# A change to a kernel

A Trainium2 kernel in raw Bass. Each change is traced through the code before it is run; then its result is given, and at the end why.

## The inputs

From the reference program:

~~~python
D_MODEL = 1024
BATCH = 1
SEQ = 1024
DEPTH = 2
GLA_HEADS = 4
GLA_DK = 64
GLA_DV = 128
GLA_GATE_RANK = 16
GLA_TAU = 16.0
GLA_CHUNK = 64
MLA_HEADS = 4
MLA_NOPE = 128
MLA_ROPE = 64
MLA_V = 128
MLA_Q_RANK = 256
MLA_KV_RANK = 128
ROPE_THETA = 10000.0
ATTN_BLOCK = 128
D_GLA = GLA_HEADS * GLA_DV
D_MLA = MLA_HEADS * MLA_V
D_MIX = D_GLA + D_MLA
D_FF = 4 * D_MODEL
N_MOD = 6
RMS_EPS = 1e-6
IN_SIZES = (GLA_HEADS * GLA_DK, GLA_HEADS * GLA_DK, D_GLA, D_GLA, GLA_GATE_RANK,
            MLA_Q_RANK, MLA_KV_RANK, MLA_ROPE)
D_IN = sum(IN_SIZES)
DEPTH_2 = 1
CHUNK = 64
EPS = 1e-6
D_MIX_2 = D_MODEL
HEAD_DIM = 64
A_WIDTH = 3 * D_MIX_2 // 8
A_HEADS = A_WIDTH // HEAD_DIM
A_BLOCK = 128
B_WIDTH = 3 * D_MIX_2 // 8
B_HEADS = B_WIDTH // HEAD_DIM
CONV_WIDTH = 4
LRU_C = 8.0
C_WIDTH = D_MIX_2 - A_WIDTH - B_WIDTH
C_GROUP_DIM = 16
C_GROUPS = C_WIDTH // C_GROUP_DIM
C_STATE = 64
OFF_A_U = 0
OFF_A_V = OFF_A_U + A_WIDTH
OFF_B_X = OFF_A_V + A_WIDTH
N_GROUPS = 4
TOP_K = 2
def setup_inputs(seed=0):
    out = dict(first_inputs(seed))
    for name, value in second_inputs(seed + 1).items():
        if name != "x":
            out[name + "_2"] = value
    return out
def setup_inputs(seed=0):
    import zlib
    import numpy as np
    out = dict(_drawn_inputs(seed))
    spreads = {}
    factors = {'gla_out_norm': 5.075,
     'q_a_norm': 8.0,
     'kv_a_norm': 7.131,
     'q_norm_nope': 8.0,
     'k_norm_nope': 8.0,
     'q_norm_rope': 8.0,
     'k_norm_rope': 8.0,
     'norm_mix_g_2': 4.18,
     'a_v_norm_g_2': 8.0,
     'a_spatial_b_2': 8.0,
     'b_conv_b_2': 4.822,
     'b_rg_b_2': 8.0,
     'b_ig_b_2': 8.0,
     'c_a_re_2': 8.0,
     'c_glu_b_2': 8.0,
     'mix_out_norm_g_2': 5.119,
     'norm_ffn_g_2': 4.619,
     'router_group_b_2': 7.712,
     'router_expert_b_2': 23.343,
     'final_norm_g_2': 8.302}
    for name, (base, spread) in spreads.items():
        noise = np.random.default_rng([zlib.crc32(name.encode()), seed]).standard_normal(out[name].shape)
        drawn = base * np.exp(spread * noise) if base else spread * noise
        out[name] = jnp.asarray(drawn.astype(out[name].dtype))
    for name, factor in factors.items():
        out[name] = (out[name] * factor).astype(out[name].dtype)
    return out
~~~

## The kernel

This version passes the check below. Parts that the changes do not touch are left out, as marked.

~~~python
import numpy as np
import concourse.bass as bass
from concourse import mybir
ALU = mybir.AluOpType
ACT = mybir.ActivationFunctionType
AX = mybir.AxisListType
F32 = mybir.dt.float32
F32R = mybir.dt.float32r
I32 = mybir.dt.int32
P = 128
class Loop:
    def __init__(self, name, reg, trips, per_trip):
        self.name, self.reg, self.trips, self.per_trip = name, reg, trips, per_trip
class Count:
    def __init__(self, owner, const, terms):
        self.owner, self.const, self.terms = owner, const, terms
class Counter:
    def __init__(self, prog, name):
        self.prog, self.name = prog, name
        self.sem = prog.nc.alloc_semaphore(name)
        self.const, self.terms, self.starts = 0, (), []
        prog.counters.append(self)
    def step(self, amount):
        self.const += amount
        return Count(self, self.const, self.terms)
    def now(self):
        return Count(self, self.const, self.terms)
    def enter(self, loop):
        per = self.prog.known.get((loop.name, self.name), 0)
        loop.per_trip[self.name] = per
        self.starts.append((self.const, self.terms))
        self.terms = self.terms + ((loop, per),)
    def leave(self, loop):
        const, terms = self.starts.pop()
        per = self.const - const
        self.prog.found[(loop.name, self.name)] = per
        self.const, self.terms = const + loop.trips * per, terms
class Engine:
    def __init__(self, prog, name, api):
        self.prog, self.api = prog, api
        self.count = Counter(prog, f"{name}_steps")
        self.last, self.seen, self.held = None, {}, False
        self.idle = prog.nc.alloc_semaphore(f"{name}_idle")
    def wait(self, *counts):
        for c in counts:
            if c is None:
                continue
            if isinstance(c, (list, tuple)):
                self.wait(*c)
                continue
            const, terms = self.prog.in_trip(c)
            key = (c.owner.name, tuple((l.name, p) for l, p in terms))
            if self.seen.get(key, -1) >= const:
                continue
            self.seen[key] = const
            if self.count.name == "sp_steps":
                self.settle()
            value = const
            for loop, per in terms:
                if per:
                    value, self.held = loop.reg * per + value, True
            self.api.wait_ge(c.owner.sem, value)
    def settle(self):
        if self.held:
            self.api.sem_inc(self.idle, 1)
        self.held = False
    def issue(self, instruction, *args, alone=False, **kw):
        if alone or any(type(a).__name__ == "AP" and a.regs_read for a in (*args, *kw.values())):
            self.settle()
        self.held = False
        return instruction(*args, **kw)
    def run(self, instruction, *args, after=(), **kw):
        self.wait(*after)
        self.issue(instruction, *args, **kw).then_inc(self.count.sem, 1)
        self.last = self.count.step(1)
        return self.last
    def then(self, instruction, *args, after=(), **kw):
        return self.run(instruction, *args, after=(self.last, *after), **kw)
    def quiet(self, instruction, *args, after=(), **kw):
        self.wait(*after)
        self.issue(instruction, *args, **kw)
class Channel:
    def __init__(self, prog, name):
        self.count = Counter(prog, name)
    def start(self, eng, out, in_, after=(), **kw):
        eng.wait(*after)
        if any(a.regs_read for a in (out, in_)):
            eng.settle()
        eng.held = False
        eng.api.dma_start(out, in_, **kw).then_inc(self.count.sem, 16)
        return self.count.step(16)
    def gather(self, eng, out, table, index, after=()):
        eng.wait(*after)
        eng.settle()
        eng.api.indirect_dma_start(out=out, out_offset=None, in_=table,
                                   in_offset=bass.IndirectOffsetOnAxis(ap=index, axis=0)).then_inc(self.count.sem, 16)
        return self.count.step(16)
    def scatter(self, eng, table, index, in_, after=()):
        eng.wait(*after)
        eng.settle()
        eng.api.indirect_dma_start(out=table, out_offset=bass.IndirectOffsetOnAxis(ap=index, axis=0), in_=in_,
                                   in_offset=None).then_inc(self.count.sem, 16)
        return self.count.step(16)
class Slot:
    def __init__(self, ring, n, ap, channel=None):
        self.ring, self.n, self.ap, self.channel = ring, n, ap, channel
        self.free, self.taken, self.held = [], False, False
    def release(self, *counts):
        self.free, self.held = list(counts), False
class Ring:
    def __init__(self, prog, name, aps, channels=None):
        self.prog, self.name, self.next = prog, name, 0
        self.slots = [Slot(self, n, ap, channels[n] if channels else None) for n, ap in enumerate(aps)]
        prog.rings.append(self)
    def take(self):
        slot = self.slots[self.next % len(self.slots)]
        self.next += 1
        assert not slot.held, f"{self.name}{slot.n} is taken before it is released"
        slot.taken = slot.held = True
        return slot
    def align(self, n):
        self.next = -(-self.next // n) * n
class Prog:
    def __init__(self, nc, known):
        self.nc, self.known, self.found = nc, known, {}
        self.counters, self.rings, self.loops = [], [], []
        self.pe = Engine(self, "pe", nc.tensor)
        self.act = Engine(self, "act", nc.scalar)
        self.dve = Engine(self, "dve", nc.vector)
        self.pool = Engine(self, "pool", nc.gpsimd)
        self.sp = Engine(self, "sp", nc.sync)
        self.engines = [self.pe, self.act, self.dve, self.pool, self.sp]
    def mark(self, name, *counts):
        self.found[("mark", name)] = [(c.owner.name, self.in_trip(c)[0]) for c in counts if c is not None]
    def in_trip(self, c):
        const, terms = c.const, []
        for loop, per in c.terms:
            if loop in self.loops:
                terms.append((loop, per))
            else:
                const += (loop.trips - 1) * self.found[(loop.name, c.owner.name)]
        return const, terms
    def before(self, name):
        out = []
        by_name = {c.name: c for c in self.counters}
        for owner, const in self.known.get(("mark", name), []):
            c = by_name[owner]
            loop = self.loops[-1]
            assert c.terms and c.terms[-1][0] is loop
            assert const - loop.per_trip[owner] > 0, (name, owner, const, loop.per_trip[owner])
            out.append(Count(c, const - loop.per_trip[owner], c.terms))
        return out
    def loop(self, name, trips):
        return _Body(self, name, trips)
    def join(self, *channels):
        engines = (self.pe, self.act, self.dve, self.pool)
        ends = [e.last for e in engines]
        for e in engines:
            e.wait(*ends, *[c.count.now() for c in channels])
class _Body:
    def __init__(self, prog, name, trips):
        self.prog, self.name, self.trips = prog, name, trips
# ... lines 163 to 187 left out
    def __exit__(self, *exc):
        if exc[0] is not None:
            return False
        p = self.prog
        for ring, outer in zip(p.rings, self.outer):
            ring.align(len(ring.slots))
            for s, (free, taken) in zip(ring.slots, outer):
                if s.taken:
                    p.mark(f"{self.name}:{ring.name}{s.n}", *s.free)
# ... lines 197 to 202 left out
        for c in p.counters:
            c.leave(self.loop)
        for e, seen in zip(p.engines, self.saved):
            e.seen = seen
            e.last = e.count.now()
        return False
AW, AH, HD = 384, 6, 64
BW, BC = 384, 3
CW, CG, CGD, CS = 256, 16, 16, 64
LRU_C = 8.0
NG, EPG = 4, 4
NE = NG * EPG
D_EXP = 512
TOP = 2
NB = 1024 * TOP // 128 + NE
NROWS = NB * 128
LOGITS = NG + NE
SCRATCH_2 = {"hn": (1024, 1024), "row_tok": (NROWS + 2 * 128, 1), "ys": (NROWS, 1024)}
INT_SCRATCH = ("row_tok",)
CHANNELS_2 = ("x2_in small2 small3 w_a_in b_in c_in lam_in w_out2_in hn_out tok_clear tok_out idx0_in idx1_in rows0_in rows1_in "
              "ys0_out ys1_out y1_in y2_in out0 w_route_in").split()
def second(k):
    spatial_gating(k)
    features_by_time(k)
    recurrence(k)
    state_space(k)
    output_and_route(k)
    placement(k)
    experts(k)
    combine(k)
def Areas2(k):
    A = Area(k.arena)
    k.yT = A.take(KC, S)
    k.hT2 = A.take(KC, S)
    return A
def spatial_gating(k):
    g, nc, d = k.g, k.g.nc, k.dram
    dve, act, pe, pool, v, s, gp = g.dve, g.act, g.pe, g.pool, nc.vector, nc.scalar, nc.gpsimd
    A = Areas2(k)
    w_a = A.take(KC, 2 * AW)
# ... lines 243 to 249 left out
    C = k.cols
# ... lines 251 to 280 left out
    act.wait(cols)
    stored = k.channel("x_out").count.now()
    st = k.stat
    with g.loop("tiles2", NT) as t:
# ... lines 285 to 295 left out
        g.mark("xn2_read", tt)
        cp = pool.run(gp.tensor_copy, k.hT2[:, :, bass.ds(t * P, P)], hT, after=[e])
        bu = k.bank()
        m = k.product(bu.ap[:, 0:AW], [(hT[:, c, :], w_a[:, c, 0:AW]) for c in range(KC)], after=[e])
# ... lines 300 to 329 left out
def features_by_time(k):
    g, nc, d = k.g, k.g.nc, k.dram
    dve, act, pe, v, s = g.dve, g.act, g.pe, nc.vector, nc.scalar
    A = Areas2(k)
# ... lines 334 to 339 left out
    for piece in range(4):
        slot, view, came = k.load_weights(wi[:, :, 2 * AW + piece * 256:2 * AW + (piece + 1) * 256], (KC, 256))
        pe.wait(came)
        for blk in range(2):
            c = 2 * piece + blk
            for half in range(2):
                cols = slice(half * 512, (half + 1) * 512)
                bank = k.bank()
                m = k.product(bank.ap, [(view[:, kc, blk * P:(blk + 1) * P], k.hT2[:, kc, cols]) for kc in range(KC)])
                if c < BC:
                    e = dve.run(v.tensor_copy, k.xpad[:, c, 3 + half * 512:3 + (half + 1) * 512], bank.ap, after=[m])
# ... lines 351 to 357 left out
def recurrence(k):
    g, nc, d = k.g, k.g.nc, k.dram
    dve, act, pe, pool, v, s, gp = g.dve, g.act, g.pe, g.pool, nc.vector, nc.scalar, nc.gpsimd
    A = Area(k.arena)
    A.skip(KC * S)
# ... lines 363 to 367 left out
    C = k.cols
    neg = k.stat[:, 0:12]
    z = pool.run(gp.memset, wr, 0.0)
    for n, name in enumerate(("b_rg_w_2", "b_ig_w_2")):
        for a in range(2):
# ... lines 373 to 401 left out
    dve.run(v.tensor_tensor, i_, i_, h, ALU.mult, after=[e])
    dve.then(v.tensor_tensor, i_, i_, th, ALU.mult, after=[e2])
# ... lines 404 to 407 left out
def state_space(k):
    g, nc, d = k.g, k.g.nc, k.dram
    dve, act, pe, pool, v, s, gp = g.dve, g.act, g.pe, g.pool, nc.vector, nc.scalar, nc.gpsimd
    A = Area(k.arena)
    A.skip(KC * S)
# ... lines 413 to 425 left out
    pw = A.take(2, 12)
    ar, ai, ldt, mag, th, cr, ci, nr, fr, fi, q1, q2 = (lam[:, n, :] for n in range(12))
    ch = k.channel("lam_in")
    for dst, name in ((ar, "c_a_re_2"), (ai, "c_a_im_2")):
# ... lines 430 to 435 left out
    dve.run(v.tensor_tensor, mag, ar, ldt, ALU.mult, after=[dt])
    a0 = dve.run(v.tensor_tensor, th, ai, ldt, ALU.mult)
    a1 = act.run(s.activation, mag, mag, ACT.Exp, after=[a0])
    s1 = sine(k, ci, th, 0.0, (q1, q2), after=[a0, a1])
    s2 = sine(k, cr, th, np.pi / 2, (q1, q2), after=[s1])
    pr_, pi_ = A.take(11, 8), A.take(11, 8)
    dve.run(v.tensor_copy, pr_[:, 0, :], cr, after=[s2])
    dve.run(v.tensor_copy, pi_[:, 0, :], ci)
    for n in range(10):
        dve.then(v.tensor_tensor, q1, pr_[:, n, :], pr_[:, n, :], ALU.mult)
# ... lines 446 to 449 left out
    dve.then(v.tensor_scalar_add, nr, nr, -1.0)
    ni = dve.run(v.tensor_tensor, th, mag, ci, ALU.mult)
    dve.then(v.tensor_tensor, fr, nr, ar, ALU.mult)
    dve.run(v.tensor_tensor, q1, th, ai, ALU.mult)
# ... lines 454 to 462 left out
    dve.run(v.tensor_tensor, fi, fi, q1, ALU.mult)
    z = pool.run(gp.memset, Bp, 0.0)
    z = pool.run(gp.memset, Cp, 0.0)
    f3 = lambda x: x.rearrange("p (q s) -> p q s", q=2)
    bp_view = Bp.rearrange("p a s (c n) -> p a s c n", n=CGD)
    with g.loop("halves", 2) as q:
        after = [z, *g.before("pads_read")]
# ... lines 470 to 481 left out
        for sg in range(4):
# ... lines 483 to 530 left out
            cs, sn = wide[:, 0, :], wide[:, 1, :]
            p1 = pool.run(gp.tensor_tensor, pr[:, 0, :], gs[:, 0, :], cs, ALU.mult, after=[sc])
            p1 = pool.run(gp.tensor_tensor, pr[:, 1, :], gs[:, 1, :], sn, ALU.mult)
            dve.then(v.tensor_tensor, pr[:, 2, :], gs[:, 0, :], sn, ALU.mult)
            p2 = dve.run(v.tensor_tensor, pr[:, 3, :], gs[:, 1, :], cs, ALU.mult)
# ... lines 536 to 560 left out
def output_and_route(k):
    g, nc, d = k.g, k.g.nc, k.dram
    dve, act, pe, pool, v, s, gp = g.dve, g.act, g.pe, g.pool, nc.vector, nc.scalar, nc.gpsimd
    A = Area(k.arena)
    A.skip(KC * S)
# ... lines 566 to 592 left out
    with g.loop("outs2", NT) as t:
# ... lines 594 to 603 left out
        bn.release(c1)
        r_ = pool.run(gp.tensor_tensor, st[:, 0:2], st[:, 0:2], spread(k.c(K_MINUS_HALF, 1), P, 2), ALU.pow, after=[c1])
        xt = x[:, bass.ds(t, 1), :].rearrange("p a n -> p (a n)")
        pe.wait(cp)
# ... lines 608 to 621 left out
        h_ = dve.run(v.scalar_tensor_tensor, hn, xt, st[:, 3:4], gain, ALU.mult, ALU.mult, after=[r_])
        sent = k.channel("hn_out").start(g.sp, d["hn"][sl, :], hn, after=[h_])
        for half in range(2):
            bank = k.bank()
# ... lines 626 to 640 left out
    def first_max(val, out_max, out_idx, out_hot, tmp):
        dve.then(v.tensor_reduce, out_max, val, AX.X, ALU.max)
        dve.then(v.tensor_tensor, tmp, val, wide(out_max, 4), ALU.is_equal)
        dve.then(v.scalar_tensor_tensor, tmp, tmp, -64.0, iota4, ALU.mult, ALU.add)
        dve.then(v.tensor_reduce, out_idx, tmp, AX.X, ALU.min)
        dve.then(v.tensor_scalar_add, out_idx, out_idx, 64.0)
        dve.then(v.tensor_tensor, out_hot, iota4, wide(out_idx, 4), ALU.is_equal)
# ... lines 648 to 650 left out
    dve.then(v.tensor_reduce, g_sum, t4, AX.X, ALU.add, after=[x4])
# ... lines 652 to 661 left out
    dve.then(v.tensor_scalar_add, den, ex, 1.0, after=[x2])
# ... lines 663 to 680 left out
    for n in range(2):
        dve.then(v.tensor_tensor, multi, hot[:, :, n, :], before_, ALU.mult)
        dve.then(v.tensor_reduce, rank[:, :, n], multi, AX.X, ALU.add)
    g.join(k.channel("hn_out"))
def placement(k):
    g, nc, d = k.g, k.g.nc, k.dram
    dve, act, pe, pool, v, s, gp = g.dve, g.act, g.pe, g.pool, nc.vector, nc.scalar, nc.gpsimd
    A = Area(k.arena)
    pad, end, start = A.take(NE), A.take(NE), A.take(NE)
    big = A.take(NT, 2, NE)
    blk = A.take(NB, NE)
    be = A.take(NB)
    dest = A.take(NT, 2)
    k.dest_i = nc.alloc_sbuf_tensor("dest_i", [P, NT, 2], I32)
    k.be_i = nc.alloc_sbuf_tensor("be_i", [P, NB], I32)
    tok_i = nc.alloc_sbuf_tensor("tok_i", [P, NT], I32)
    zero_i = nc.alloc_sbuf_tensor("zero_i", [P, NB + 2], I32)
    z = dve.run(v.memset, zero_i[:], 0)
    cleared = k.channel("tok_clear").start(g.sp, d["row_tok"].rearrange("(p n) o -> p (n o)", p=P), zero_i[:], after=[z])
    dve.then(v.tensor_scalar, pad, k.cnt, 1.0 / P, (P - 1) / P - 0.5 + 1.0 / 256, ALU.mult, ALU.add)
    dve.then(v.tensor_scalar_add, pad, pad, MAGIC)
# ... lines 702 to 708 left out
    dve.then(v.tensor_copy, k.dest_i[:], dest)
    ti = dve.run(v.tensor_copy, tok_i[:], k.c(K_TOK, NT))
    dve.run(v.tensor_scalar_mul, be, k.c(K_IOTA, NB), float(P))
    dve.then(v.tensor_tensor, blk, spread(end.unsqueeze(1), P, NB, NE), spread(be.unsqueeze(2), P, NB, NE), ALU.is_le)
    dve.then(v.tensor_reduce, be, blk, AX.X, ALU.add)
    dve.then(v.tensor_scalar_min, be, be, float(NE - 1))
    b_ = dve.then(v.tensor_copy, k.be_i[:], be)
    for t in range(NT):
        for n in range(2):
            tab = k.channel("tok_out").scatter(pool, d["row_tok"], k.dest_i[:, t, n:n + 1], tok_i[:, t:t + 1],
                                               after=[cleared, b_, ti])
    k.table = tab
    g.sp.wait(b_)
    pool.wait(tab)
    g.sp.wait(tab)
    g.join()
def experts(k):
    g, nc, d = k.g, k.g.nc, k.dram
    dve, act, pe, pool, v, s, gp = g.dve, g.act, g.pe, g.pool, nc.vector, nc.scalar, nc.gpsimd
    A = Area(k.arena)
    A.skip(2 * KC * S)
    half_matrix = KC * D_EXP // 2
    pieces = [k.arena[:, n * half_matrix:(n + 1) * half_matrix] for n in range(4)] + [A.take(half_matrix) for _ in range(2)]
    ring = Ring(g, "expert_weights", pieces, k.expert_channels)
    high = Ring(g, "expert_high", [k.weights[:, n, :] for n in range(4)])
    xg = [A.take(D) for _ in range(2)]
    x_hi, x_lo = ([k.rounded(A.take(KC, P)) for _ in range(2)] for _ in range(2))
    sg, su = A.take(D_EXP), A.take(D_EXP)
    h_hi, h_lo = (k.rounded(A.take(4, P)) for _ in range(2))
    ys = [A.take(D) for _ in range(2)]
    idx = [nc.alloc_sbuf_tensor(f"idx{n}", [P, 1], I32) for n in range(2)]
    wg, wu, wd = (d[n][0] for n in ("expert_w_gate_2", "expert_w_up_2", "expert_w_down_2"))
    def rows_of(blk, n, after=()):
        ci = k.channel(f"idx{n}_in").start(pool, idx[n][:], d["row_tok"][bass.ds(blk * P, P), :], after=after)
        return k.channel(f"rows{n}_in").gather(pool, xg[n], d["hn"], idx[n][:], after=[ci])
    def turn_rows(n, rows):
        for half in range(2):
            bank = k.bank()
            tt = k.turn([(bank.ap[:, j * P:(j + 1) * P], xg[n][:, (4 * half + j) * P:(4 * half + j + 1) * P]) for j in range(4)],
                        after=rows)
            hi, lo = (x_[n][:, 4 * half:4 * half + 4, :].rearrange("p a n -> p (a n)") for x_ in (x_hi, x_lo))
            e = act.run(s.activation, hi, bank.ap, ACT.Copy, after=[tt])
            e = dve.run(v.tensor_tensor, lo, bank.ap, hi.bitcast(F32), ALU.subtract, after=[e])
            bank.release(e)
        return tt, e
    def halves(w, e, rows):
        src = w[bass.ds(e, 1)].rearrange("o (k p) n -> p (o k) n", p=P)
        n = rows // P // 2
        return [k.load_from(ring, src[:, i * n:(i + 1) * n], (n, half_matrix // n)) for i in range(2)]
    def high_part(piece):
        slot, w, came = piece
        hi = high.take()
        view = k.rounded(hi.ap.rearrange("p (a b) -> p a b", b=w.shape[2]))
        made = act.run(s.activation, view, w, ACT.Copy, after=[came, *hi.free])
        return hi, view, made
    def low_part(eng, api, piece, hi):
        w = piece[1]
        return k.rounded(w), eng.run(api.tensor_tensor, k.rounded(w), w, hi[1].bitcast(F32), ALU.subtract, after=[hi[2]])
    def products(banks, parts, piece, hi, lo, after=()):
        r_hi, r_lo = parts
        n = hi[0][1].shape[1]
        pe.wait(*after)
        for i in range(2):
            pe.wait(hi[i][2])
            for b_, bank in enumerate(banks):
                cols = slice(b_ * 512, (b_ + 1) * 512)
                m = k.product(bank.ap, [(r[:, i * n + c, :], hi[i][1][:, c, cols]) for c in range(n) for r in (r_hi, r_lo)],
                              start=i == 0, stop=False)
            hi[i][0].release(m)
        for i in range(2):
            for b_, bank in enumerate(banks):
                cols = slice(b_ * 512, (b_ + 1) * 512)
                m = k.product(bank.ap, [(r_hi[:, i * n + c, :], lo[i][0][:, c, cols]) for c in range(n)], after=[lo[i][1]],
                              start=False, stop=i == 1)
            piece[i][0].release(m)
        return m
    _, e_ = turn_rows(0, [rows_of(0, 0)])
    pe.wait(e_)
    rows_of(1, 1)
    pe.wait(k.channel("rows1_in").count.now())
    pool.wait(pe.last)
    with g.loop("blocks", NB // 2) as b:
        for n in range(2):
            blk = 2 * b + n
            g.sp.settle()
            e = nc.sync.value_load(k.be_i[0:1, bass.ds(blk, 1)], min_val=0, max_val=NE - 1)
            gate_in, up_in, down_in = halves(wg, e, D), halves(wu, e, D), halves(wd, e, D_EXP)
            gate_hi = [high_part(p) for p in gate_in]
            gate_lo = [low_part(pool, gp, *p) for p in zip(gate_in, gate_hi)]
            rows = rows_of(blk + 2, n, after=g.before("rows0_read") if n == 0 else [rows1_read])
            bg, bu = k.bank(), k.bank()
            m = products([bg], (x_hi[n], x_lo[n]), gate_in, gate_hi, gate_lo, after=g.before(f"turned{n}"))
            up_hi = [high_part(p) for p in up_in]
            up_lo = [low_part(dve, v, *p) for p in zip(up_in, up_hi)]
            sx = act.run(s.activation, sg, bg.ap, ACT.Silu, after=[m])
            bg.release(sx)
            m = products([bu], (x_hi[n], x_lo[n]), up_in, up_hi, up_lo)
            down_hi = [high_part(p) for p in down_in]
            down_lo = [low_part(dve, v, down_in[0], down_hi[0])]
            hx = dve.run(v.tensor_tensor, su, sg, bu.ap, ALU.mult, after=[m, sx])
            bu.release(hx)
            if n == 0:
                tt, e1 = turn_rows(1, g.before("rows1_ready"))
                pe.wait(e1)
                rows1_read, rows0 = tt, rows
            else:
                tt, e1 = turn_rows(0, [rows0])
                g.mark("turned0", e1)
                g.mark("rows1_ready", rows)
                g.mark("rows0_read", tt)
            bank = k.bank()
            tt = k.turn([(bank.ap[:, j * P:(j + 1) * P], su[:, j * P:(j + 1) * P]) for j in range(4)], after=[hx])
            hi, lo = (x_.rearrange("p a n -> p (a n)") for x_ in (h_hi, h_lo))
            e_ = act.run(s.activation, hi, bank.ap, ACT.Copy, after=[tt])
            e_ = dve.run(v.tensor_tensor, lo, bank.ap, hi.bitcast(F32), ALU.subtract, after=[e_])
            bank.release(e_)
            down_lo.append(low_part(dve, v, down_in[1], down_hi[1]))
            banks = [k.bank(), k.bank()]
            m = products(banks, (h_hi, h_lo), down_in, down_hi, down_lo, after=[e_])
            for half, bank in enumerate(banks):
                o = dve.run(v.tensor_copy, ys[n][:, half * 512:(half + 1) * 512], bank.ap, after=[m, *g.before(f"ys{n}_sent")])
                bank.release(o)
            k.channel(f"ys{n}_out").start(g.act, d["ys"][bass.ds(blk * P, P), :], ys[n], after=[o])
            g.mark(f"ys{n}_sent", k.channel(f"ys{n}_out").count.now())
    g.join(k.channel("ys0_out"), k.channel("ys1_out"))
def combine(k):
    g, nc, d = k.g, k.g.nc, k.dram
    dve, act, pe, pool, v, s, gp = g.dve, g.act, g.pe, g.pool, nc.vector, nc.scalar, nc.gpsimd
    A = Area(k.arena)
    y1, y2 = A.take(2, D), A.take(2, D)
    gain, junk = A.take(D), A.take(D)
    A2 = Area(k.arena)
    got = k.channel("small2").start(g.act, gain, d["final_norm_g_2"].partition_broadcast(P))
    st = k.stat
    dve.wait(got)
    for t in range(NT):
        n = t % 2
        xt = k.x2[:, t, :]
        if t >= 2:
            pool.wait(used[t - 2])
        r1 = k.channel("y1_in").gather(pool, y1[:, n, :], d["ys"], k.dest_i[:, t, 0:1])
        r2 = k.channel("y2_in").gather(pool, y2[:, n, :], d["ys"], k.dest_i[:, t, 1:2])
        if t == 0:
            used, queue = [], []
        dve.run(v.scalar_tensor_tensor, xt, y1[:, n, :], k.gates[:, t, 0:1], xt, ALU.mult, ALU.add, after=[r1])
        a = dve.then(v.scalar_tensor_tensor, xt, y2[:, n, :], k.gates[:, t, 1:2], xt, ALU.mult, ALU.add, after=[r2])
        used.append(a)
        q = act.run(s.activation, junk, xt, ACT.Square, accum_out=st[:, 2 * n:2 * n + 1], after=[a])
        r_ = k.rsqrt_mean(st[:, 2 * n + 1:2 * n + 2], st[:, 2 * n:2 * n + 1], D, after=[q])
        o = dve.run(v.scalar_tensor_tensor, xt, xt, st[:, 2 * n + 1:2 * n + 2], gain, ALU.mult, ALU.mult, after=[r_])
        k.channel("out").start(g.sp, d["out"][0, t * P:(t + 1) * P, :], xt, after=[o])
    g.sp.wait(k.channel("out").count.now())
S, D, DEPTH = 1024, 1024, 2
NT, KC = S // P, D // P
GH, DK, DV, GR = 4, 64, 128, 16
MH, NOPE, ROPE, MV, QR, KVR = 4, 128, 64, 128, 256, 128
HALF_ROPE = ROPE // 2
D_FF = 4 * D
D_IN = 2 * GH * DK + 2 * GH * DV + GR + QR + KVR + ROPE
C_Q, C_K = 0, GH * DK
C_V = 2 * GH * DK
C_O = C_V + GH * DV
C_A = C_O + GH * DV
C_M = C_A + GR
EPS = 1e-6
TAU = 16.0
LEVELS = P.bit_length() - 1
MASKED = -1e30
TWO_PI = 2 * np.pi
MAGIC = 1.5 * 2.0 ** 23
K_ID, K_ONE = 0, P
K_LEVEL = 2 * P
K_CAUSAL = K_LEVEL + LEVELS * P
K_BEFORE = K_CAUSAL + P
K_FREQ = K_BEFORE + P
K_IOTA = K_FREQ + HALF_ROPE
K_TOK = K_IOTA + 32
K_MINUS_HALF = K_TOK + NT
K_END = K_MINUS_HALF + 1
# ... lines 888 to 903 left out
ARENA = 38300
HEAD_START = 400
CHANNELS = ("setup_in x_copy bias_in gains_in w_in_in x_in q_out o_out q_in att_out0 att_out1 w_out_in x_all_in mixed_in "
            "x_out out").split() + CHANNELS_2
class Kit:
    def __init__(self, g, dram):
        self.g, self.dram = g, dram
        nc = g.nc
        self.psum = nc.alloc_psum_tensor("psum", [P, 8, 512], F32)
# ... lines 913 to 915 left out
        self.ring = Ring(g, "weights", [self.weights[:, n, :] for n in range(4)],
                         [Channel(g, f"weights{n}_in") for n in range(4)])
        self.const = nc.alloc_sbuf_tensor("const", [P, K_END], F32)
        self.arena = self.memory("arena", ARENA)
        self.scratch = nc.alloc_sbuf_tensor("scratch", [P, 1024], F32)
        self.stat = nc.alloc_sbuf_tensor("stat", [P, 64], F32)
        self.expert_channels = [Channel(g, f"expert{n}_in") for n in range(6)]
        self.channels = {name: Channel(g, name) for name in CHANNELS}
    def memory(self, name, words):
        self.starts[name] = -(-self.g.nc.sbuf_base // 32) * 32
        return self.g.nc.alloc_sbuf_tensor(name, [P, words], F32)
    def rounded(self, view):
        name, words = view.tensor.name, int(np.prod(view.shape[1:]))
        key = (name, view.offset, words)
        if key not in self.twins:
            self.twins[key] = self.g.nc.alloc_sbuf_tensor_at(f"{name}_r{len(self.twins)}", [P, words], F32R,
                                                             offset=self.starts[name] + 4 * view.offset)
        return bass.AP(self.twins[key], 0, ((words, P), *view.ap[1:]))
    def channel(self, name):
        return self.channels[name]
    def c(self, at, n=P):
        return self.const[:, at:at + n]
    def ident(self, n=P):
        return self.const[0:n, K_ID:K_ID + n]
    def load_weights(self, src, shape, extra=()):
        slot = self.ring.take()
        n = int(np.prod(shape))
        view = slot.ap[:, 0:n]
        if len(shape) == 2:
            view = view.rearrange("p (a b) -> p a b", b=shape[1])
        sp = self.g.sp
        sp.wait(*slot.free)
        return slot, view, slot.channel.start(sp, view, src, after=extra)
    def load_wide(self, src, shape):
        self.ring.align(2)
        one, two = self.ring.take(), self.ring.take()
        view = self.weights[:, one.n:one.n + 2, :].rearrange("p a b -> p (a b)").rearrange("p (a b) -> p a b", b=shape[1])
        return (one, two), view, one.channel.start(self.g.sp, view, src, after=[*one.free, *two.free])
    def load_from(self, ring, src, shape):
        slot = ring.take()
        view = slot.ap.rearrange("p (a b) -> p a b", b=shape[1])
        return slot, view, slot.channel.start(self.g.sp, view, src, after=slot.free)
    def bank_after(self, held):
        while self.banks.slots[self.banks.next % 8] in held:
            self.banks.next += 1
        return self.bank()
    def xc_sel(self, q, cols):
        return self.xc_in[:, bass.ds(q, 1), cols].rearrange("p o n -> p (o n)")
    def bank(self):
        slot = self.banks.take()
        self.g.pe.wait(*slot.free)
        return slot
    def bank_pair(self):
        self.banks.align(2)
        pair = [self.bank(), self.bank()]
        return pair, self.psum[:, pair[0].n:pair[0].n + 2, :]
    def release(self, slots, *counts):
        for slot in slots:
            slot.release(*counts)
    def product(self, out, pairs, after=(), start=True, stop=True):
        pe, nc = self.g.pe, self.g.nc
        pe.wait(*after)
        for n, (lhs, rhs) in enumerate(pairs):
            last = n == len(pairs) - 1
            (pe.run if last else pe.quiet)(nc.tensor.matmul, out, lhs, rhs, start=start and n == 0, stop=stop and last)
        return pe.last
    def split_product(self, out, quads, after=()):
        pairs = [p for lh, ll, rh, rl in quads for p in ((lh, rh), (lh, rl), (ll, rh))]
        return self.product(out, pairs, after=after)
    def turn(self, outs_ins, after=()):
        pe, nc = self.g.pe, self.g.nc
        pe.wait(*after)
        for n, (out, in_) in enumerate(outs_ins):
            last = n == len(outs_ins) - 1
            (pe.run if last else pe.quiet)(nc.tensor.transpose, out, in_, self.ident(in_.shape[0]),
                                         alone=in_.shape[0] < P or in_.shape[1] < P)
        return pe.last
    def rsqrt_mean(self, out, total, width, after=()):
        pool, gp = self.g.pool, self.g.nc.gpsimd
        pool.run(gp.tensor_scalar, out, total, 1.0 / width, EPS, ALU.mult, ALU.add, after=after, alone=True)
        return pool.then(gp.tensor_tensor, out, out, spread(self.c(K_MINUS_HALF, 1), P, out.shape[1]), ALU.pow)
    def silu_factor(self, out, in_, after=(), scale=-1.0):
        act, dve, nc = self.g.act, self.g.dve, self.g.nc
        e = act.run(nc.scalar.activation, out, in_, ACT.Exp, scale=scale, after=after)
        dve.run(nc.vector.tensor_scalar_add, out, out, 1.0, after=[e])
        return dve.then(nc.vector.reciprocal, out, out)
def spread(ap, *shape):
    return ap.broadcast_to(list(shape))
def sine(k, out, angle, shift, tmp, after=()):
    dve, v = k.g.dve, k.g.nc.vector
    turns, rest = tmp
    c1 = 6.28125
    c2 = float(np.float32(TWO_PI - c1))
    c3 = float(TWO_PI - c1 - c2)
    dve.run(v.tensor_scalar, turns, angle, 1.0 / TWO_PI, shift / TWO_PI, ALU.mult, ALU.add, after=after)
    dve.then(v.tensor_scalar_add, turns, turns, MAGIC)
    dve.then(v.tensor_scalar_add, turns, turns, -MAGIC)
    dve.then(v.scalar_tensor_tensor, rest, turns, -c1, angle, ALU.mult, ALU.add)
    dve.then(v.scalar_tensor_tensor, rest, turns, -c2, rest, ALU.mult, ALU.add)
    dve.then(v.scalar_tensor_tensor, rest, turns, -c3, rest, ALU.mult, ALU.add)
    dve.then(v.tensor_scalar_add, rest, rest, shift)
    r = dve.then(v.tensor_scalar, rest, rest, 3.1415925, -3.1415925, ALU.min, ALU.max)
    return k.g.act.run(k.g.nc.scalar.activation, out, rest, ACT.Sin, after=[r])
def setup(k):
    g, nc, d = k.g, k.g.nc, k.dram
    load = k.channel("setup_in")
    for e in (g.pe, g.act, g.dve, g.pool):
        e.api.sem_inc(e.count.sem, HEAD_START)
        e.count.step(HEAD_START)
    for name in ("q_out", "o_out", "att_out0", "att_out1", "x_out", "hn_out", "ys0_out", "ys1_out"):
        c = k.channel(name).count
        g.act.api.sem_inc(c.sem, 16)
        c.step(16)
    k.channel("x_copy").start(g.pool, d["x_res"][0:S], d["x"][0])
    copied = k.channel("x_copy").start(g.pool, d["x_res"][S:S + P], d["x"][0, 0:P])
    k.pos_i = nc.alloc_sbuf_tensor("pos_i", [P, NT], I32)
    k.cond = nc.alloc_sbuf_tensor("cond", [P, KC], F32)
    k.cos = nc.alloc_sbuf_tensor("cos", [P, NT, HALF_ROPE], F32)
    k.sin = nc.alloc_sbuf_tensor("sin", [P, NT, HALF_ROPE], F32)
    load.start(g.sp, k.const[:], d["const"])
    load.start(g.sp, k.pos_i[:], d["positions"][0].rearrange("(t p) -> p t", p=P), allow_slow_non_contiguous=True)
    here = load.start(g.sp, k.cond[:], d["c"][0].rearrange("(k p) -> p k", p=P), allow_slow_non_contiguous=True)
    k.ready = here
    pos = k.arena[:, 0:NT]
    ang = k.arena[:, 1024:1024 + NT * HALF_ROPE]
    tmp = [k.arena[:, o:o + NT * HALF_ROPE] for o in (2048, 3072)]
    g.dve.run(nc.vector.tensor_copy, pos, k.pos_i[:], after=[here])
    a = g.dve.then(nc.vector.tensor_tensor, ang.rearrange("p (t f) -> p t f", t=NT),
                   spread(pos.unsqueeze(2), P, NT, HALF_ROPE), spread(k.c(K_FREQ, HALF_ROPE).unsqueeze(1), P, NT, HALF_ROPE), ALU.mult)
    s1 = sine(k, k.sin[:].rearrange("p t f -> p (t f)"), ang, 0.0, tmp, after=[a])
    sine(k, k.cos[:].rearrange("p t f -> p (t f)"), ang, np.pi / 2, tmp, after=[s1])
    f = k.silu_factor(k.scratch[:, 0:KC], k.cond[:], after=[here])
    c = g.dve.then(nc.vector.tensor_tensor, k.cond[:], k.cond[:], k.scratch[:, 0:KC], ALU.mult)
    k.x_stored = copied
    k.mod = nc.alloc_sbuf_tensor("mod", [P, 2, 2, KC], F32)
    k.gate = nc.alloc_sbuf_tensor("gate", [P, 2, D], F32)
    k.small = nc.alloc_sbuf_tensor("small", [P, 1024], F32)
    g.join()
def modulation(k, layer):
    g, nc, d = k.g, k.g.nc, k.dram
    bias_rows = k.arena[0:48, 0:P]
    bias_cols = k.arena[:, 128:128 + 48]
# ... lines 1058 to 1100 left out
def normed(k, x, xn, stat, after=()):
    g, nc = k.g, k.g.nc
    ss, rstd = stat[:, 0:1], stat[:, 1:2]
    q = g.act.run(nc.scalar.activation, xn, x, ACT.Square, accum_out=ss, after=after)
    r = k.rsqrt_mean(rstd, ss, D, after=[q])
    return g.dve.run(nc.vector.tensor_scalar, xn, x, rstd, None, ALU.mult, after=[r])
def turned_in(k, xn, out, part, after=(), free=()):
# ... lines 1108 to 1124 left out
def mixer_tiles(k, layer):
    g, nc, d = k.g, k.g.nc, k.dram
    dve, act, pe, pool, v, s, gp = g.dve, g.act, g.pe, g.pool, nc.vector, nc.scalar, nc.gpsimd
    A = Area(k.arena)
    w_qk, w_am = A.take(KC, 512), A.take(KC, GR + 448)
# ... lines 1130 to 1154 left out
    rt = A.take(2, MH + 1, HALF_ROPE)
    q_out, qpe_out = A.take(MH, P), A.take(MH, P)
    st = k.stat
    S_ = k.small
# ... lines 1159 to 1162 left out
    def col(dst, name, n):
        return ch.start(g.act, dst, d[name][layer].rearrange("(k p) -> p k", p=n), allow_slow_non_contiguous=True)
# ... lines 1165 to 1176 left out
    o_slots, w_o, came_o = k.load_wide(wi[:, :, C_O:C_O + 512], (KC, 512))
    zero = pool.run(gp.memset, state, 0.0)
    g.pe.wait(small, came_w, came_v, came_o)
    g.dve.wait(small, zero)
    g.act.wait(small)
    g.pe.wait(zero)
    def norm_tile(i, after=(), turned=()):
        x_in = k.channel("x_in").start(g.sp, xt, d["x_res"][bass.ds(i * P, P), :], after=after)
        return normed(k, xt, xn, st, after=[x_in, *turned])
    n0 = norm_tile(0, after=k.x_ready)
    _, first = turned_in(k, xn, lambda c: hT[:, c, :], 0, after=[n0])
# ... lines 1188 to 1190 left out
    with g.loop("tiles", NT) as t:
# ... lines 1192 to 1210 left out
        dve.then(v.tensor_scalar, z, z, 0.0, None, ALU.min, after=[az])
        act.then(s.activation, la, la, ACT.Exp, scale=-1.0)
        ln = act.then(s.activation, la, la, ACT.Ln, bias=1.0)
        dve.then(v.tensor_tensor, la, z, la, ALU.subtract, after=[ln])
# ... lines 1215 to 1231 left out
        wide = lambda ap, n: spread(ap.unsqueeze(1), P, n, 2, P)
        kx_late = pool.run(gp.tensor_tensor, kl[:, late:], wide(qk[:, 2:4, :], 2), decay[:, late:], ALU.mult,
                           after=[e_dec, e_k, *read])
        dve.run(v.tensor_tensor, kl[:, 0:late], wide(qk[:, 2:4, :], late), decay[:, 0:late], ALU.mult, after=[e_dec, e_q, e_k, *read])
# ... lines 1236 to 1255 left out
        k.silu_factor(go, b_go.ap, after=[m_go, *g.before("go_read")])
# ... lines 1257 to 1293 left out
        dve.run(v.tensor_scalar, st[:, 20:21], st[:, 20:21], 1.0 / ROPE, EPS, ALU.mult, ALU.add)
        r = pool.run(gp.tensor_tensor, st[:, 8:21], st[:, 8:21], spread(k.c(K_MINUS_HALF, 1), P, 13), ALU.pow, after=[dve.last])
        dve.run(v.tensor_tensor, q3[:, :, 0:NOPE], q3[:, :, 0:NOPE], spread(st[:, 8:12].unsqueeze(2), P, MH, NOPE), ALU.mult, after=[r])
        qn_ready = dve.last
# ... lines 1298 to 1304 left out
        lo, hi = slice(0, HALF_ROPE), slice(HALF_ROPE, ROPE)
# ... lines 1306 to 1339 left out
        g.mark("qh_read", m, rot)
        e1 = act.run(s.activation, q_out.rearrange("p h n -> p (h n)"), bt.ap, ACT.Copy, scale=qn_g, after=[m, *g.before("q_sent")])
        bt.release(e1)
        bt = k.bank()
# ... lines 1344 to 1356 left out
        bt.release(e)
        k.channel("q_out").start(g.sp, d["q_all"][:, :, bass.ds(t * P, P)].rearrange("h p n -> p h n"), q_out, after=[e1, e2])
        k.channel("q_out").start(g.sp, d["qpe_all"][:, :, bass.ds(t * P, P)].rearrange("h p n -> p h n"), qpe_out[0:ROPE])
        g.mark("q_sent", k.channel("q_out").count.now())
        b_kd = k.bank()
        m = k.turn([(b_kd.ap[:, gi * P:(gi + 1) * P], kd[:, gi, :]) for gi in range(2)], after=[x1])
# ... lines 1363 to 1392 left out
        g.mark("go_read", of)
        k.channel("o_out").start(g.sp, d["mixed"][bass.ds(t * P, P), 0:512], o, after=[of])
        g.mark("o_sent", k.channel("o_out").count.now())
    for slot in (*v_slots, *o_slots):
        slot.release(pe.last)
    g.join(k.channel("o_out"), k.channel("q_out"))
def attention(k):
    g, nc, d = k.g, k.g.nc, k.dram
    dve, act, pe, v, s = g.dve, g.act, g.pe, nc.vector, nc.scalar
    A = Area(k.arena)
# ... lines 1403 to 1410 left out
    with g.loop("heads", MH) as h:
        after = [*g.before("q_read"), k.channel("q_out").count.now()]
        ch.start(g.sp, qT, d["q_all"][bass.ds(h, 1)].rearrange("a p n -> p (a n)"), after=after)
        q_in = ch.start(g.sp, qpeT[0:ROPE], d["qpe_all"][bass.ds(h, 1)].rearrange("a p n -> p (a n)"))
# ... lines 1415 to 1420 left out
        def scores(qt):
            w = (qt + 1) * P
            pair, sc = k.bank_pair()
            sc = sc.rearrange("p a b -> p (a b)")
            for lo in range(0, w, 512):
                hi = min(lo + 512, w)
                kh = k.kT[:, bass.ds(h, 1), lo:hi].rearrange("p a n -> p (a n)")
                m = k.product(sc[:, lo:hi], [(qT[:, qt * P:(qt + 1) * P], kh)], stop=False)
                m = k.product(sc[:, lo:hi], [(qpeT[0:ROPE, qt * P:(qt + 1) * P], k.kpeT[0:ROPE, lo:hi])], start=False)
            return pair, sc, m
# ... lines 1431 to 1464 left out
        for n in range(2):
            g.mark(f"att_out{n}", *sent[n])
            g.mark(f"probT_read{n}", *pv_read[n])
            g.mark(f"prob_read{n}", *exp_read[n])
    g.join(k.channel("att_out0"), k.channel("att_out1"))
def output_and_norm(k, layer):
    g, nc, d = k.g, k.g.nc, k.dram
    dve, act, pe, v, s = g.dve, g.act, g.pe, nc.vector, nc.scalar
    A = Area(k.arena)
# ... lines 1474 to 1482 left out
    act.wait(came_x)
    made = [k.channel(n).count.now() for n in ("o_out", "att_out0", "att_out1")]
    mm = mixed[0]
    with g.loop("outs", NT) as t:
# ... lines 1487 to 1506 left out
        hi = act.run(s.activation, h_hi[here], hT[here], ACT.Copy, after=made)
# ... lines 1508 to 1510 left out
def feed_forward(k, layer):
    g, nc, d = k.g, k.g.nc, k.dram
    dve, act, pe, pool, v, s, gp = g.dve, g.act, g.pe, g.pool, nc.vector, nc.scalar, nc.gpsimd
    A = Area(k.arena)
    x, h_lo, h_hi = A.take(NT, D), A.take(KC, S), A.take(KC, S)
# ... lines 1516 to 1524 left out
    def load_up(n):
        slot, w, came = k.load_weights(wu[:, :, n * 256:n * 256 + 256] if isinstance(n, int) else wu[:, :, bass.ds(n * 256, 256)],
                                       (KC, 256))
        hi = act.run(s.activation, up_hi, w, ACT.Copy, after=[came, *up_read])
        lo = pool.run(gp.tensor_tensor, k.rounded(w), w, up_hi.bitcast(F32), ALU.subtract, after=[hi])
        return slot, k.rounded(w), lo
    def load_down(n):
        src = wd[n] if isinstance(n, int) else wd[bass.ds(n, 1)].rearrange("a p k n -> p (a k) n")
        slot, w, came = k.load_weights(src, (2, D))
        e = dve.run(v.tensor_tensor, w, w, spread(k.gate[:, 1:2, :], P, 2, D), ALU.mult, after=[came])
        hi = act.run(s.activation, down_hi, w, ACT.Copy, after=[e, *down_read])
        lo = dve.run(v.tensor_tensor, k.rounded(w), w, down_hi.bitcast(F32), ALU.subtract, after=[hi])
        return slot, k.rounded(w), lo
    def up(b, slot, lo_w, ready):
        pe.wait(ready)
        for blk in range(2):
            for tok in range(2):
                bank = k.bank()
                cols, wc = slice(tok * 512, (tok + 1) * 512), slice(blk * P, (blk + 1) * P)
                m = k.split_product(bank.ap, [(up_hi[:, c, wc], lo_w[:, c, wc], h_hi[:, c, cols], h_lo[:, c, cols]) for c in range(KC)])
                whole, lo, hi = u[b][:, blk, cols], u_lo[b][:, blk, cols], u_hi[b][:, blk, cols]
                r = act.run(s.activation, whole, bank.ap, ACT.Relu, after=[m, *u_read[b]])
                bank.release(r)
# ... lines 1548 to 1566 left out
    def step(n, b):
        w_up, w_down = load_up(n), load_down(n - 1)
        up(b, *w_up)
        down(1 - b, *w_down)
# ... lines 1571 to 1583 left out
    down(1, *load_down(chunks - 1))
    k.channel("x_out").start(g.act, d["x_res"][0:S].rearrange("(t p) n -> p t n", p=P), x, after=[dve.last])
    g.join(k.channel("x_out"))
class Area:
    def __init__(self, arena):
        self.arena, self.at = arena, 0
    def skip(self, n):
        self.at += n
    def take(self, *shape):
        n = int(np.prod(shape))
        view = self.arena[:, self.at:self.at + n]
        self.at += n
        assert self.at <= ARENA, self.at
        names = " ".join(f"d{i}" for i in range(len(shape)))
        if len(shape) > 1:
            view = view.rearrange(f"p ({names}) -> p {names}", **{f"d{i}": w for i, w in enumerate(shape) if i})
        return view
def program(nc, d, known):
# ... lines 1602 to 1604 left out
    with g.loop("layers", DEPTH) as layer:
# ... lines 1606 to 1610 left out
        feed_forward(k, layer)
        g.mark("x_stored", k.channel("x_out").count.now())
    second(k)
    return g.found
_SCRATCH = {"x_res": (S + P, D), "q_all": (MH, P, S), "qpe_all": (MH, ROPE, S), "mixed": (S, D), **SCRATCH_2}
def _declare(nc, arrays, mybir_):
    d = {n: nc.dram_tensor(f"in_{n}", a.shape, mybir_.dt.from_np(a.dtype), kind="ExternalInput").ap() for n, a in arrays.items()}
    for n, shape in _SCRATCH.items():
        kind = I32 if n in INT_SCRATCH else F32
        d[n] = nc.dram_tensor(f"tmp_{n}", shape, kind, kind="Internal").ap()
    d["out"] = nc.dram_tensor("out", (1, S, D), F32, kind="ExternalOutput").ap()
    return d
# ... lines 1623 to 1630 left out
    for _ in range(2):
# ... lines 1632 to 1636 left out
~~~

## The check

Each version is built for the chip and then run in the instruction-level simulator with its race detector on. The run must end, and the outputs must be finite and agree with the reference within bounds. A version can fail by a data race, a semaphore race, a deadlock, NaN or inf, wrong values, a read of memory that it has not written, or a refusal by the build. The simulator fills memory that was never written with NaN and refuses most reads of bytes that still belong to an earlier tile. The race detector takes semaphore waits and drains, with what follows from them, as order. Queue order serves between TensorE's matmuls and transposes, except in the row-tile case below; on another engine it does not order a compute instruction's write after an earlier compute instruction's read, whatever the distance. It also counts as data races, when nothing orders them, two engines on one PSUM bank and 32-partition quadrant, reads included; two matmuls from different row tiles of one tiling mode into one bank and quadrant; and two Pool instructions in which different Q7 cores both read or both write the same 16 partitions, the cores being counted from each operand's start partition. A wait on an engine's compute instruction covers its earlier compute instructions. Most reads of SBUF or PSUM bytes last written under another tensor's name are refused, padding included.

## Change 1, to the kernel above

~~~diff
--- before.py
+++ after.py
@@ -794,7 +794,7 @@
             e = nc.sync.value_load(k.be_i[0:1, bass.ds(blk, 1)], min_val=0, max_val=NE - 1)
             gate_in, up_in, down_in = halves(wg, e, D), halves(wu, e, D), halves(wd, e, D_EXP)
             gate_hi = [high_part(p) for p in gate_in]
-            gate_lo = [low_part(pool, gp, *p) for p in zip(gate_in, gate_hi)]
+            gate_lo = [low_part(pool, gp, gate_in[0], gate_hi[0]), low_part(dve, v, gate_in[1], gate_hi[1])]
             rows = rows_of(blk + 2, n, after=g.before("rows0_read") if n == 0 else [rows1_read])
             bg, bu = k.bank(), k.bank()
             m = products([bg], (x_hi[n], x_lo[n]), gate_in, gate_hi, gate_lo, after=g.before(f"turned{n}"))
@@ -828,7 +828,7 @@
             for half, bank in enumerate(banks):
                 o = dve.run(v.tensor_copy, ys[n][:, half * 512:(half + 1) * 512], bank.ap, after=[m, *g.before(f"ys{n}_sent")])
                 bank.release(o)
-            k.channel(f"ys{n}_out").start(g.act, d["ys"][bass.ds(blk * P, P), :], ys[n], after=[o])
+            k.channel(f"ys{n}_out").start(pool, d["ys"][bass.ds(blk * P, P), :], ys[n], after=[o])
             g.mark(f"ys{n}_sent", k.channel(f"ys{n}_out").count.now())
     g.join(k.channel("ys0_out"), k.channel("ys1_out"))
 def combine(k):
~~~

### Trace

1. The hunks, in order.
   - Hunk 1: `gate_lo[1]` is computed by `low_part(dve, v, ...)` instead of on Pool. It touches expert_weights slot 1, the `expert_high` slot of `gate_hi[1]`, and the dve and pool step counts.
   - Hunk 2: the store of `ys[n]` to `d["ys"]` starts on the Pool queue instead of ACT. It touches semaphores ys0_out and ys1_out, and it moves the wait on `o` from ACT to Pool.

2. Hunk 1, operands and reads. `low_part` runs `tensor_tensor` in place on an SBUF piece, through the same `k.rounded(w)` name, with `after=[hi[2]]`. `hi[2]` is the ACT copy, which waited on `came`, so DVE sees both the DMA and the high part. `up_lo` already uses this form on DVE. PE takes `after=[lo[i][1]]`, now a dve count for i=1, so the consumer follows its new producer.

3. Hunk 1, is the `gate_hi` slot rewritten too early? The high ring has 4 slots and 6 takes per block. For n=0, gate takes 0,1, up takes 2,3 and down takes 0,1. For n=1, gate takes 2,3, up takes 0,1 and down takes 2,3. In n=0, `down_hi` overwrites slots 0,1 after `sx` in ACT order. `sx` waits on the final gate product, which waited on both `gate_lo` entries. That covers the DVE read as well as the Pool read.

4. Hunk 2, registers and semaphores. `blk` on Pool is already used by `rows_of`, and `Channel.start` calls `settle` when registers are read. The setup adds 16 to ys0_out from ACT. DVE waits on `before("ys0_sent")`, which is 16 in trip 0, 32 in trip 1 and 16+16b in general, before it writes `ys[0]`. The store follows `o`, so its +16 comes after that wait. No two increments can meet one wait.

5. Could Pool now block itself? Pool waits on `o` of block k, then runs `gate_lo[0]` and `rows_of` of block k+1. `o` depends on that block's down products and low parts, all earlier in program order. There is no cycle. In `combine`, the gathers follow `g.join(ys0_out, ys1_out)`, which Pool also waits on.

6. The removed wait: ACT no longer waits on `o`. What did ACT learn from it? `o` has `after=[m]`, where `m` is the last low product of down, and that product waited on `down_lo[0]` and `down_lo[1]`. `down_lo` reads the high slots. Yet the high slot is released earlier: `hi[i][0].release(m)` sits in the first loop of `products`, before any low product. So the slot's free count alone does not cover the reader in `low_part`.

7. Follow slot 1 from n=0 to n=1.
   - n=0: ACT writes `down_hi[1]` in slot 1. DVE order is `hx`, the turn_rows subtract, `e_` (the h_lo subtract), then `down_lo[1]`, which reads slot 1.
   - n=1: ACT order is gate_hi[0], gate_hi[1] (slots 2,3), up_hi[0] (slot 0), up_hi[1] (slot 1), then `sx`. `up_hi[1]` overwrites slot 1 with `after=[came, *hi.free]`.
   - `hi.free` is the down high product for i=1. Before it, PE waited on `e_` and on `hi[i][2]`. `e_` precedes `down_lo[1]` on DVE, so it proves nothing about that read.

8. Do other ACT waits cover it? ACT's n=0 activation into `h_hi` waits on `tt`, which follows `hx`; that covers `up_lo` and `down_lo[0]`, both before `hx`, but not `down_lo[1]`. `came` for the up pieces comes from SP loads into weight slots 2,3, free after n=0's up low products; SP's next down load (slots 4,5) is issued after them. The gate loads wait on gate low products. The down banks' frees go back about 8 takes, to an earlier block. The gate_hi frees are n=0 up products. None reaches `down_lo[1]`.

9. So DVE's read of slot 1 and ACT's write of slot 1 are on two engines with no chain of waits. The bass model needs a wait for cross-engine dependencies, and the Trainium skill says the engines are independent processors ordered only by semaphores (architecture overview). The detector works on waits, so a favourable timing does not close this. From n=1 to the next trip the same shape repeats on slot 3; part of that passes through the unprinted loop enter, but the n=0 to n=1 case is wholly in the printed body.

10. Other ACT writes: `sg` is read by `hx`, covered by `tt`; `h_hi` is read by PE and by `e_`, covered by the next block's `tt`. These stay ordered.

11. Weighing: hunk 1 holds. Hunk 2 takes away the only order between `down_lo[1]` on DVE and the next block's `up_hi[1]` on ACT. The values would probably survive in time, but a data race on the high-part slot is the expected first failure.

Verdict before the run: it fails with a data race (chance of passing: 7 in 100).

### Result

The version failed with a data race.

~~~text
RaceCondition: Single-core race (core 0)
WRITE(weight_ring_r9_4160) without proper synchronization with prior op READ(weight_ring_r9_4160) which is DVE instruction #3443, but this WRITE is only synchronized with DVE instructions through #3442.
Prior Instruction I-9070 : DVE TensorTensor out=[dt.float32r@arena_r23_9069_set:[[2048, 128], [1, 2048]]] in=[dt.float32@arena_set+18432:[[38300, 128], [1, 2048]], dt.float32@weight_ring_r9_4160_set:[[2048, 128], [1, 2048]]] op=AluOpType.subtract  update:S[dve_steps]++1
Current Instruction I-9272 : ACT Activation out=[dt.float32r@weight_ring_r9_4160_set:[[2048, 128], [1, 2048]]] in=[dt.float32@arena_set+6144:[[38300, 128], [1, 2048]], 0, 1, 0] func=ActivationFunctionType.Copy  update:S[act_steps]++1
~~~

## Trying a fix

Steps 6 to 9 found this fault. The READ by DVE #3443 subtracts from `arena`+18432, which is `down_in[1]`: `down_lo[1]`. The WRITE reads `arena`+6144, piece 3: `up_hi[1]`. Its `hi.free` holds only PE's product, whose wait on `e_` reaches #3442.

~~~diff
--- before.py
+++ after.py
@@ -775,5 +775,5 @@
                 m = k.product(bank.ap, [(r[:, i * n + c, :], hi[i][1][:, c, cols]) for c in range(n) for r in (r_hi, r_lo)],
                               start=i == 0, stop=False)
-            hi[i][0].release(m)
+            hi[i][0].release(m, lo[i][1])
         for i in range(2):
             for b_, bank in enumerate(banks):
~~~

Each high slot is now freed by both of its readers, so `high_part` makes ACT wait for the low part on DVE or Pool before it rewrites the slot, across trips too through the marks. `down_lo[1]` never depends on the next block's `up_hi[1]`, so no cycle appears. Step counts and space are unchanged. The remaining risks are the unprinted loop entry, which must restore two counts per slot, and another order that ACT's lost wait on `o` had supplied. Chance of passing: 90 in 100.

The patched version stopped with an error in the simulator.

~~~text
RuntimeError: Attempt to update semaphore #151 ys0_out in software dma but it must start at 0 and instead its value is 16
~~~

### A second try, on top of the first

The run shows the first fault gone: no race is reported, and another fault that it hid now stops the run. `setup` lists `ys0_out` and `ys1_out` among the names whose semaphores ACT raises by 16, so that `before` has a positive count in trip 0. That suited stores from ACT. Hunk 2 starts the store on Pool, which makes it a software DMA, and such a DMA demands a semaphore that starts at 0; semaphore #151 `ys0_out` holds 16. `ys1_out` has the same slip and would follow. Pool must keep the store, yet `before` still needs 16 counted before the loop. A first DMA on each channel, issued by Pool from the joined `hn` into the rows that the channel's first store overwrites, supplies it. The other listed names have no printed Pool store.

~~~diff
--- before.py
+++ after.py
@@ -788,4 +788,6 @@
     pe.wait(k.channel("rows1_in").count.now())
     pool.wait(pe.last)
+    for n in range(2):
+        k.channel(f"ys{n}_out").start(pool, d["ys"][n * P:(n + 1) * P, :], d["hn"][0:P, :])
     with g.loop("blocks", NB // 2) as b:
         for n in range(2):
@@ -1023,5 +1025,5 @@
         e.api.sem_inc(e.count.sem, HEAD_START)
         e.count.step(HEAD_START)
-    for name in ("q_out", "o_out", "att_out0", "att_out1", "x_out", "hn_out", "ys0_out", "ys1_out"):
+    for name in ("q_out", "o_out", "att_out0", "att_out1", "x_out", "hn_out"):
         c = k.channel(name).count
         g.act.api.sem_inc(c.sem, 16)
~~~

Both semaphores now start at 0 and rise only by Pool's DMAs. The count before the loop is still 16, so the waits keep their values 16+16b. DVE waits for 16 before it writes `ys[n]`, and the real store waits on `o`, so the preliminary write of the same rows is ordered first. `hn` was joined on Pool and has no later writer. The remaining risk is a further rule on software DMAs or something in unprinted lines. Chance of passing: 87 in 100.

The patched version passed the check.

The run confirms that the race and the refused semaphore start are both gone; the version was not run on a chip. The run before it stopped at an early store, so only this one settles the absence of a race for the whole kernel. The patch cures both faults and keeps both hunks. It gives up some freedom for ACT, which now waits for each low part before it reuses a high slot, and adds two DRAM copies on Pool. No run tested hunk 1 alone, so it is proven only beside the longer release.

## Why change 1 failed

Two rules decide the case. The first is the checker's: waits make order. Before the change ACT's store of `ys` carried `after=[o]`, and `o` is a later DVE step than `down_lo[1]`, so that wait covered the read although the slot's release did not. The Trainium skill's architecture overview calls unsynchronised concurrent access a real hazard, so a chip could read overwritten high parts.

The second is that a software DMA's semaphore must be 0 when a DMA first uses it. The simulator's message states it for software DMA, and the Trainium skill's DMA page gives the same rule for a DMA semaphore. Before the change the stores were issued from ACT, a hardware queue, and the check accepted their start at 16.

The trace in hindsight. The forecast of the first failure was right. Step 7 decided it, after step 6 asked what ACT had learned from `o`; steps 6 and 7 hold. Its words "`e_` precedes `down_lo[1]` on DVE" fit #3442 against #3443. Step 9's carry into the next trip (slot 3) leans partly on the unprinted loop enter, and the step says so. The first result settles that none of the waits weighed in step 8 orders the pair; it does not settle whether values would survive.

The trace missed the second fault. Step 4 noted that setup adds 16 to `ys0_out` from ACT, and weighed the waits and increments, but did not ask whether a store from Pool accepts a semaphore that does not start at 0. The patched version keeps the counts of step 4 but takes the first 16 from a Pool DMA. It also keeps hunk 1, which is thereby sound at least under the longer release.

To carry over. When a DMA start moves to another engine's queue, list what its wait told the old engine, and check that each later read or write of this engine that relied on it is still ordered by a chain of waits. A slot freed on one consumer's count does not cover a second consumer on another engine, unless waits order that count after the second consumer's read. Check also that the DMA's semaphore starts at a value that the new queue accepts: a software DMA from Pool needs 0.
